# A change to a kernel

A Trainium2 kernel in Tile. Each change is traced through the code before it is run; then its result is given, and at the end why.

## The inputs

From the reference program:

~~~python
D_MODEL = 1024
BATCH = 1
SEQ = 512
DEPTH = 2
CHUNK = 64
Q_BLOCK = 128
N_A = DEPTH // 2
N_B = DEPTH - N_A
ALPHA = (2.0 * DEPTH) ** 0.25
BETA = (8.0 * DEPTH) ** -0.25
A_HEAD_DIM = 64
A_HEADS = D_MODEL // A_HEAD_DIM
LORA_W = 64
LORA_A = 64
LORA_G = 128
GN_EPS = 64e-5
B_HEAD_DIM = 64
B_HEADS = D_MODEL // (2 * B_HEAD_DIM)
SUBLN_EPS = 1e-5
REL_BUCKETS = 32
REL_MAX_DIST = 128
D_FF = 4 * D_MODEL
LN_EPS = 1e-5
kernel_name = "rwkv7_diffattn_yoco_deepnorm"
_drawn_inputs = setup_inputs
def setup_inputs(seed: int = 0) -> dict:
    key = jax.random.key(seed)
    ks = iter(jax.random.split(key, 40))
    d = D_MODEL
    f32 = jnp.float32
    def nrm(shape, s):
        return jax.random.normal(next(ks), shape, f32) * s
    x = jax.random.normal(next(ks), (BATCH, SEQ, d), f32)
    a_mu = jax.random.uniform(next(ks), (N_A, 6, d), f32)
    a_w_r = nrm((N_A, d, d), d ** -0.5)
    a_w_k = nrm((N_A, d, d), d ** -0.5)
    a_w_v = nrm((N_A, d, d), BETA * d ** -0.5)
    a_w_o = nrm((N_A, d, d), BETA * d ** -0.5)
    a_w0 = jax.random.uniform(next(ks), (N_A, d), f32, -6.0, 1.0)
    a_w1 = nrm((N_A, d, LORA_W), d ** -0.5)
    a_w2 = nrm((N_A, LORA_W, d), 0.5 * LORA_W ** -0.5)
    a_a0 = nrm((N_A, d), 0.1)
    a_a1 = nrm((N_A, d, LORA_A), d ** -0.5)
    a_a2 = nrm((N_A, LORA_A, d), 0.5 * LORA_A ** -0.5)
    a_g1 = nrm((N_A, d, LORA_G), d ** -0.5)
    a_g2 = nrm((N_A, LORA_G, d), LORA_G ** -0.5)
    a_k_k = 0.85 + nrm((N_A, d), 0.05)
    a_k_a = 1.0 + nrm((N_A, d), 0.05)
    a_r_k = nrm((N_A, A_HEADS, A_HEAD_DIM), 0.1)
    a_lnx_g = 1.0 + nrm((N_A, d), 0.05)
    a_lnx_b = nrm((N_A, d), 0.01)
    b_w_kv = jnp.concatenate([nrm((d, d), d ** -0.5), nrm((d, d), BETA * d ** -0.5)], axis=1)
    b_w_q = nrm((N_B, d, d), d ** -0.5)
    b_lam = nrm((N_B, 4, B_HEAD_DIM), 0.1)
    b_subln_g = 1.0 + nrm((N_B, 2 * B_HEAD_DIM), 0.05)
    b_w_o = nrm((N_B, d, d), BETA * d ** -0.5)
    rel_bias = nrm((REL_BUCKETS, B_HEADS), 0.5)
    mlp_w1 = nrm((DEPTH, d, D_FF), BETA * d ** -0.5)
    mlp_w2 = nrm((DEPTH, D_FF, d), BETA * D_FF ** -0.5)
    ln_g = 1.0 + nrm((DEPTH, 2, d), 0.05)
    ln_b = nrm((DEPTH, 2, d), 0.01)
    return {"x": x, "a_mu": a_mu, "a_w_r": a_w_r, "a_w_k": a_w_k, "a_w_v": a_w_v,
            "a_w_o": a_w_o, "a_w0": a_w0, "a_w1": a_w1, "a_w2": a_w2, "a_a0": a_a0,
            "a_a1": a_a1, "a_a2": a_a2, "a_g1": a_g1, "a_g2": a_g2, "a_k_k": a_k_k,
            "a_k_a": a_k_a, "a_r_k": a_r_k, "a_lnx_g": a_lnx_g, "a_lnx_b": a_lnx_b,
            "b_w_kv": b_w_kv, "b_w_q": b_w_q, "b_lam": b_lam, "b_subln_g": b_subln_g,
            "b_w_o": b_w_o, "rel_bias": rel_bias, "mlp_w1": mlp_w1, "mlp_w2": mlp_w2,
            "ln_g": ln_g, "ln_b": ln_b}
def setup_inputs(seed=0):
    import zlib
    import numpy as np
    out = dict(_drawn_inputs(seed))
    spreads = {}
    factors = {'a_w1': 8.0,
     'a_w2': 8.0,
     'a_a0': 6.934,
     'a_k_k': 20.461,
     'a_k_a': 5.46,
     'a_lnx_g': 5.964,
     'a_lnx_b': 34.443,
     'b_lam': 8.0,
     'b_subln_g': 4.683}
    for name, (base, spread) in spreads.items():
        noise = np.random.default_rng([zlib.crc32(name.encode()), seed]).standard_normal(out[name].shape)
        drawn = base * np.exp(spread * noise) if base else spread * noise
        out[name] = __import__('jax').numpy.asarray(drawn.astype(out[name].dtype))
    for name, factor in factors.items():
        out[name] = (out[name] * factor).astype(out[name].dtype)
    return out
~~~

## The kernel

This version passes the check below. Parts that the changes do not touch are left out, as marked.

~~~python
import math
from contextlib import ExitStack
import concourse.bass as bass
import concourse.tile as tile
from concourse import mybir
from concourse._compat import with_exitstack
F32 = mybir.dt.float32
F32R = mybir.dt.float32r
I32 = mybir.dt.int32
AF = mybir.ActivationFunctionType
ALU = mybir.AluOpType
AX = mybir.AxisListType
PSUM = bass.MemoryType.PSUM
DRAM = bass.MemoryType.DRAM
P = 128
D = 1024
T = 512
NT = T // P
NK = D // P
CH = 64
NCH = T // CH
HD = 64
NPAIR = 8
WCOL = 256
ALPHA = 4.0 ** 0.25
CDEC = math.exp(-0.5)
GN_EPS = 64e-5
LN_EPS = 1e-5
SUBLN_EPS = 1e-5
LAMBDA_INIT = 0.8 - 0.6 * math.exp(-0.3)
SCALE = HD ** -0.5
# ... lines 32 to 45 stand in the diff
        self.n = 0
    def pool(self, name, bufs=1, side=None, space=None, ctx=None):
        kw = {}
        if side is not None:
            kw["side"] = side
        if space is not None:
            kw["space"] = space
        if space is None:
            kw["reuse_waits"] = "tile"
        return (ctx or self.ctx).enter_context(self.tc.tile_pool(name=name, bufs=bufs, **kw))
    def t(self, pool, tag, shape, dt=F32, bufs=None):
        self.n += 1
        kw = {} if bufs is None else {"bufs": bufs}
        return pool.tile(list(shape), dt, tag=tag, name=f"{tag}_{self.n}", **kw)
    def mul(self, eng, out, in0, in1):
        return eng.tensor_tensor(out=out, in0=in0, in1=in1, op=ALU.mult)
    def rsqrt(self, pool, tag, v, shape, bufs=4):
        nc = self.nc
        y = self.t(pool, tag, shape, bufs=bufs)
        w = self.t(pool, tag, shape, bufs=bufs)
        nc.vector.tensor_scalar(out=y.bitcast(I32), in0=v.bitcast(I32), scalar1=-0.5,
                                scalar2=1597463007.0, op0=ALU.mult, op1=ALU.add)
        for _ in range(3):
            nc.vector.tensor_tensor(out=w, in0=y, in1=y, op=ALU.mult)
            nc.vector.scalar_tensor_tensor(out=w, in0=w, scalar=-0.5, in1=v, op0=ALU.mult, op1=ALU.mult)
            nc.vector.scalar_tensor_tensor(out=y, in0=w, scalar=1.5, in1=y, op0=ALU.add, op1=ALU.mult)
        return y
    def split(self, hi, lo, src, lo_eng=None):
        self.nc.scalar.copy(out=hi, in_=src)
        (lo_eng or self.nc.vector).tensor_tensor(out=lo, in0=src, in1=hi, op=ALU.subtract)
    def weight(self, src, lo_eng=None):
        hi = self.t(self.wp, "whi", [P, NK, WCOL], F32R)
        lo = self.t(self.wp, "wlo", [P, NK, WCOL], F32R)
        h = NK // 2
        for i in range(2):
            s = self.t(self.ws, "wst", [P, h, WCOL])
            self.nc.sync.dma_start(out=s.rearrange("p k c -> p (k c)"), in_=src[:, i * h * WCOL:(i + 1) * h * WCOL])
            self.split(hi[:, i * h:(i + 1) * h], lo[:, i * h:(i + 1) * h], s, lo_eng)
        return hi, lo
    def mm3(self, ps, lhs, rhs, first, last):
        (lh, ll), (rh, rl) = lhs, rhs
        mm = self.nc.tensor.matmul
        mm(ps, lh, rh, start=first, stop=False)
        mm(ps, lh, rl, start=False, stop=False)
        mm(ps, ll, rh, start=False, stop=last)
    def dbg(self, name, ap):
        d = self.a.get("dbg", {})
        if name in d:
            self.nc.sync.dma_start(out=d[name], in_=ap)
    def setup(self):
        nc, a = self.nc, self.a
        cp = self.pool("const")
        self.cp = cp
        self.cst = self.t(cp, "cst", [P, NCST])
        self.cv = self.t(cp, "cv", [P, NVEC, NK])
        nc.sync.dma_start(out=self.cv, in_=a["cvec"])
# ... lines 102 to 116 stand in the diff
            V.tensor_scalar(out=cka, in0=cv[:, V_KA, :], scalar1=-1.0, scalar2=1.0, op0=ALU.mult, op1=ALU.add)
            nka = self.t(lp, "nka", [P, NK])
            V.tensor_scalar_mul(nka, cv[:, V_KA, :], -1.0)
            nkk = self.t(lp, "nkk", [P, NK])
            V.tensor_scalar_mul(nkk, cv[:, V_KK, :], -1.0)
            self.hg = self.t(lp, "hg", [P, T])
# ... lines 123 to 148 stand in the diff
                                      in_=gd["ab"].rearrange("p h c t -> p (h c) t")[r0:r0 + 32, :, 32 * half:32 * half + 32])
            def inv(g):
                gd = grp[g]
                self.inverse(ip, nbD[g], gbD[g])
                for q in range(2):
# ... lines 154 to 288 stand in the diff
        self.acc = [self.t(rp, f"acc{i}", [P, D]) for i in range(NT)]
        self.xh = [self.t(rp, f"xh{i}", [P, 4, T], F32R) for i in range(2)]
        self.xl = [self.t(rp, f"xl{i}", [P, 4, T], F32R) for i in range(2)]
        for i in range(NT):
            nc.sync.dma_start(out=self.acc[i], in_=a["x"][i * P:(i + 1) * P, :])
        with ExitStack() as ph:
            yp = self.pool("yT", 1, ctx=ph)
            yhi, ylo = [], []
            for p in range(NPAIR):
                yt = self.t(yp, "yt", [P, NT, P], bufs=3)
                nc.sync.dma_start(out=yt.rearrange("p a b -> p (a b)"), in_=self.yD[p])
                hi = self.t(yp, "yh", [P, NT, P], F32R, bufs=NPAIR)
                lo = self.t(yp, "yl", [P, NT, P], F32R, bufs=NPAIR)
                self.split(hi, lo, yt)
                yhi.append(hi)
# ... lines 304 to 323 stand in the diff
                              d["ar"][hs, 4 * b + c].rearrange("p a t -> p (a t)"), start=True, stop=True)
# ... lines 325 to 341 stand in the diff
        if zero:
            self.nc.vector.memset(t[ru, 0], 0.0)
        return t
    def inverse(self, ip, nbD, gbD):
        nc = self.nc
        V = nc.vector
        NU = self.t(ip, "nu", [P, 32, 32])
        GU = self.t(ip, "gu", [P, 16, 32])
        nc.sync.dma_start(out=GU, in_=self.a["i32"])
        for r in range(2):
            nc.sync.dma_start(out=NU[64 * r:64 * r + 64], in_=nbD.rearrange("p f u s t -> (p f u) s t"))
        for s in range(31):
            n, m = 31 - s, s // 2 + 1
            tm = self.t(ip, "gtm", [P, 144], bufs=2)
            tmv = tm[:, 0:m * n].rearrange("p (i t) -> p i t", t=n)
            gv = GU[:, 0:m, s + 1:32]
            V.tensor_tensor(out=tmv, in0=GU[:, 0:m, s:s + 1].to_broadcast([P, m, n]),
                            in1=NU[:, s:s + 1, s + 1:32].to_broadcast([P, m, n]), op=ALU.mult)
            V.tensor_tensor(out=gv, in0=gv, in1=tmv, op=ALU.add)
        for r in range(2):
            nc.sync.dma_start(out=gbD.rearrange("p f u (j r) t -> r (p f u) j t", r=2)[r], in_=GU[64 * r:64 * r + 64])
    def elementwise(self, ep, lp, p, psA):
        nc, cst, cv = self.nc, self.cst, self.cv
        V, S, G, PE = nc.vector, nc.scalar, nc.gpsimd, nc.tensor
        cols = slice(p * P, (p + 1) * P)
        q = p % 2
        cvh, cka, nka, nkk = self.cc
        w2 = self.t(lp, "w2", [64, P], bufs=2)
        nc.sync.dma_start(out=w2, in_=self.a["w2"][:, cols])
        a2 = self.t(lp, "a2", [64, P], bufs=2)
        nc.sync.dma_start(out=a2, in_=self.a["a2"][:, cols])
        def c3(t):
            return t.rearrange("p (c t) -> p c t", t=CH)
        k32 = self.t(ep, "k32", [P, T], bufs=2)
        nc.sync.dma_start(out=k32, in_=self.kD[p])
        r32 = self.t(ep, "r32", [P, T], bufs=2)
        nc.sync.dma_start(out=r32, in_=self.rD[p])
# ... lines 379 to 405 stand in the diff
        V.tensor_tensor(out=k32, in0=k32, in1=av, op=ALU.mult)
# ... lines 407 to 422 stand in the diff
        V, S, PE = nc.vector, nc.scalar, nc.tensor
# ... lines 424 to 430 stand in the diff
        sv = d["sv"]
        cp = S.copy
        for h in range(2):
            PE.matmul(ch[R, 0, h, :], d["ra"][:, h, c, 0:CH], sv[:, 0, h, :], start=True, stop=True)
        cp(out=rs[R], in_=ch[R, 0])
        for h in range(2):
            PE.matmul(ch[R1, 1, h, :], gt[R1, 8 * h + c, :], rs[R1, h, :], start=True, stop=True)
        cp(out=sv[R1, 1], in_=ch[R1, 1])
        for h in range(2):
            PE.matmul(ch[R2, 0, h, :], ab[R1, h, c, 32:64], sv[R1, 1, h, :], start=True, stop=True)
        V.tensor_tensor(out=rs[R2], in0=ch[R2, 0], in1=rs[R2], op=ALU.add)
        for h in range(2):
            PE.matmul(ch[R2, 1, h, :], gt[R2, 8 * h + c, :], rs[R2, h, :], start=True, stop=True)
        cp(out=sv[R2, 1], in_=ch[R2, 1])
        nxt = None
# ... lines 446 to 466 stand in the diff
        cols = slice(p * P, (p + 1) * P)
# ... lines 468 to 478 stand in the diff
        V.tensor_tensor(out=y3, in0=y3, in1=m.unsqueeze(2).to_broadcast([P, 8, HD]), op=ALU.subtract)
        sq = self.t(yp, "gsq", [P, 8, HD], bufs=1)
        S.activation(out=sq, in_=y3, func=AF.Square)
        s2 = self.t(yp, "gs2", [P, 8], bufs=2)
        V.tensor_reduce(out=s2, in_=sq, axis=AX.X, op=ALU.add)
# ... lines 484 to 504 stand in the diff
            w = self.weight(w4[g])
            for tt in range(NT):
                ps = self.t(self.psA, "a", [P, T])
                for k in range(NK):
                    self.mm3(ps[:, 0:WCOL], (yhi[k][:, tt, :], ylo[k][:, tt, :]), (w[0][:, k, :], w[1][:, k, :]),
                             k == 0, k == NK - 1)
                o = self.acc[tt][:, g * WCOL:(g + 1) * WCOL]
                self.nc.vector.scalar_tensor_tensor(out=o, in0=o, scalar=ALPHA, in1=ps[:, 0:WCOL], op0=ALU.mult, op1=ALU.add)
    def ln(self, i, final=False):
        nc, a = self.nc, self.a
        V, S, G, PE = nc.vector, nc.scalar, nc.gpsimd, nc.tensor
        with self.tc.tile_pool(name=f"ln{i}", bufs=1, reuse_waits="tile") as lp:
            gb = self.t(lp, "gb", [P, 2, D])
            nc.sync.dma_start(out=gb[:, 0, :], in_=a["lng"][i:i + 1, :].to_broadcast([P, D]))
            nc.sync.dma_start(out=gb[:, 1, :], in_=a["lnb"][i:i + 1, :].to_broadcast([P, D]))
            for tt in range(NT):
                x = self.acc[tt]
                st = self.t(lp, "st", [P, 2, 6], bufs=2)
                for j in range(2):
                    V.bn_stats(out=st[:, j, :], in_=x[:, j * T:(j + 1) * T])
                mv = self.t(lp, "mv", [P, 2], bufs=2)
# ... lines 526 to 542 left out
    def proj_T(self, w, c0, ps):
        for k in range(NK):
            self.mm3(ps, (w[0][:, k, c0:c0 + P], w[1][:, k, c0:c0 + P]), self.xk(k), k == 0, k == NK - 1)
    def mlp(self, l):
        nc, a = self.nc, self.a
        V, S, G = nc.vector, nc.scalar, nc.gpsimd
        with ExitStack() as ph:
            hp = self.pool("h", 1, ctx=ph)
            for grp in range(4):
                hs = []
# ... lines 553 to 575 left out
    def attention(self):
        nc, a = self.nc, self.a
        V, S, G, PE = nc.vector, nc.scalar, nc.gpsimd, nc.tensor
        with ExitStack() as ph:
# ... lines 580 to 602 left out
            sg = self.t(ap, "sg", [P, P])
# ... lines 604 to 609 left out
            for g in range(4):
                wk = self.weight(a["kv"][g])
# ... lines 612 to 630 left out
                for f in range(2):
# ... lines 632 to 634 left out
                    src = bD[h, 256:512]
# ... lines 636 to 642 left out
                    ss = self.t(ap, "ss", [P, NT], bufs=2)
                    for qb in range(NT):
# ... lines 645 to 647 left out
                        for s in range(2):
                            hs = slice(64 * s, 64 * s + 64)
# ... lines 650 to 665 left out
                        pt = self.t(psT, "t", [P, NT, P])
# ... lines 667 to 678 left out
                    pt = self.t(psT, "t", [P, NT, P])
# ... lines 680 to 683 left out
                    hi = self.t(ap, "yh", [P, NT, P], F32R, bufs=NPAIR)
                    lo = self.t(ap, "yl", [P, NT, P], F32R, bufs=NPAIR)
# ... lines 686 to 690 left out
def trunk_kernel(ctx: ExitStack, tc: tile.TileContext, a):
    tr = Trunk(ctx, tc, a)
# ... lines 693 to 700 left out
def layout(inp):
    import numpy as np
    f = {k: np.asarray(v) for k, v in inp.items()}
    def cols(w):
        k, n = w.shape
        return np.ascontiguousarray(w.reshape(k // 1024, NK, P, n // WCOL, WCOL).transpose(0, 3, 2, 1, 4)
                                    ).reshape(k // 1024, n // WCOL, P, NK * WCOL)
    def chan(v):
        return v.reshape(-1, NK, P).transpose(2, 0, 1)
    o = {}
    x = f["x"][0]
    o["x"] = np.ascontiguousarray(x)
# ... lines 713 to 725 stand in the diff
    o["lng"], o["lnb"] = f["ln_g"].reshape(4, D), f["ln_b"].reshape(4, D)
    o["lam"], o["subg"], o["relb"] = f["b_lam"].reshape(1, 4 * HD), f["b_subln_g"], f["rel_bias"]
    rel = np.arange(640) - 511
    n = np.abs(rel)
    large = 8 + sum((n >= b).astype(np.int64) for b in (12, 16, 23, 32, 46, 64, 91))
    bucket = np.where(rel > 0, 16, 0) + np.where(n < 8, n, large)
    o["onehot"] = (np.arange(32)[:, None] == bucket[None, :]).astype(np.float32)
    p = np.arange(P)
    cst = np.zeros((P, NCST), np.float32)
    cst[:, C_ID:C_ID + P] = np.eye(P)
# ... lines 736 to 742 stand in the diff
    cst[:64, C_B2] = 1.0
    cst[64:, C_B2 + 1] = 1.0
    cst[:, C_SM:C_SM + T] = (np.arange(T) % CH != 0)[None, :]
    cst[:, C_J:C_J + P] = np.eye(P)[::-1]
    o["cst"] = cst
    i32 = np.eye(32, dtype=np.float32)
    o["i32"] = np.concatenate([np.broadcast_to(i32[r::2], (64, 16, 32)) for r in range(2)])
    return o
def build(inputs, dbg=None):
    import numpy as np
    import concourse.bacc as bacc
    nc = bacc.Bacc("TRN2", target_bir_lowering=False, num_devices=1)
    arrays, a = {}, {}
    for n, v in layout(inputs).items():
        v = np.ascontiguousarray(v)
        arrays[f"in_{n}"] = v
        a[n] = nc.dram_tensor(f"in_{n}", v.shape, mybir.dt.from_np(v.dtype), kind="ExternalInput").ap()
    a["out"] = nc.dram_tensor("out_0", (T, D), F32, kind="ExternalOutput").ap()
# ... lines 761 to 768 left out
~~~

## The check

Each version is built for the chip and then run in the instruction-level simulator with its race detector on. The run must end, and the outputs must be finite and agree with the reference within bounds. A version can fail by a data race, a semaphore race, a deadlock, NaN or inf, wrong values, a read of memory that it has not written, or a refusal by the build. The simulator fills memory that was never written with NaN and refuses most reads of bytes that still belong to an earlier tile. Tile gives a tile its slot at its first write; tiles of one tag take their slots in the order in which the code first writes them, while other ready work may be reordered; a deadlock over slots is found when the kernel is built.

## Change 1, to the kernel above

~~~diff
--- before.py
+++ after.py
@@ -32,14 +32,13 @@
 NEG = -1.0e30
 C_ID = 0
 C_MASK = 128
-C_I64 = 256
-C_SEL = 320
-C_B2 = 448
-C_SM = 450
-C_J = 962
-NCST = 962 + 128
-V_MU, V_W0, V_A0, V_KK, V_KA, V_RK = 0, 6, 7, 8, 9, 10
-NVEC = 11
+C_SEL = 256
+C_B2 = 384
+C_SM = 386
+C_J = 898
+NCST = 898 + 128
+V_MU, V_W0, V_A0, V_KK, V_KA, V_RK, V_LG, V_LB = 0, 6, 7, 8, 9, 10, 11, 12
+NVEC = 13
 class Trunk:
     def __init__(self, ctx, tc, a):
         self.ctx, self.tc, self.nc, self.a = ctx, tc, tc.nc, a
@@ -102,15 +101,39 @@
         nc.sync.dma_start(out=self.cst, in_=a["cst"])
         self.ident = self.cst[:, C_ID:C_ID + P]
         self.dr = self.pool("dr", space=DRAM)
+    def wunit(self, src, kh, lo_eng=None):
+        h = NK // 2
+        hi = self.t(self.wp, "whi", [P, h, WCOL], F32R)
+        lo = self.t(self.wp, "wlo", [P, h, WCOL], F32R)
+        s = self.t(self.ws, "wst", [P, h, WCOL])
+        self.nc.sync.dma_start(out=s.rearrange("p k c -> p (k c)"), in_=src[:, kh * h * WCOL:(kh + 1) * h * WCOL])
+        self.split(hi, lo, s, lo_eng)
+        return hi, lo
     def rwkv(self):
         nc, a, tc = self.nc, self.a, self.tc
         V, S, G, PE = nc.vector, nc.scalar, nc.gpsimd, nc.tensor
         cst, cv = self.cst, self.cv
+        self.kD = self.t(self.dr, "kD", [NPAIR, P, T])
+        self.rD = self.t(self.dr, "rD", [NPAIR, P, T])
+        self.vD = self.t(self.dr, "vD", [T, D])
+        self.rnD = self.t(self.dr, "rnD", [16, T])
+        nbD = self.t(self.dr, "nbD", [4, 2, 2, 16, 32, 32])
+        gbD = self.t(self.dr, "gbD", [4, 2, 2, 16, 32, 32])
+        self.yD = self.t(self.dr, "yD", [NPAIR, P, T])
+        self.psA = self.ctx.enter_context(tc.tile_pool(name="psA", bufs=2, space=PSUM))
+        psA = self.psA
         with ExitStack() as ph:
-            lc = ph.enter_context(ExitStack())
-            lp = self.pool("lora", 1, ctx=lc)
-            ip = self.pool("inv", 1, ctx=lc)
-            ep = self.pool("ew", 1, side="right", ctx=ph)
+            psE = self.pool("psE", 2, space=PSUM, ctx=ph)
+            psB = self.pool("psB", 4, space=PSUM, ctx=ph)
+            lp = self.pool("lora", 1, ctx=ph)
+            ip = self.pool("inv", 1, ctx=ph)
+            ep = self.pool("ew", 1, ctx=ph)
+            ar_ = self.pool("arena", 12, ctx=ph)
+            wx = ph.enter_context(ExitStack())
+            self.ws = self.pool("ws1", 2, side="right", ctx=wx)
+            self.wp = self.pool("wp1", 2, side="right", ctx=wx)
+            xc = wx.enter_context(ExitStack())
+            xp = self.pool("xp", 1, side="right", ctx=xc)
             cvh = self.t(lp, "cvh", [P, 2, NK])
             S.activation(out=cvh, in_=cv[:, V_W0:V_A0 + 1, :], func=AF.Copy, scale=0.5)
             cka = self.t(lp, "cka", [P, NK])
@@ -123,26 +146,103 @@
             self.hw = self.t(lp, "hw", [64, T])
             self.ha = self.t(lp, "ha", [64, T])
             self.cc = (cvh, cka, nka, nkk)
-            self.kD = self.t(self.dr, "kD", [NPAIR, P, T])
-            self.rD = self.t(self.dr, "rD", [NPAIR, P, T])
-            self.vD = self.t(self.dr, "vD", [T, D])
-            self.rnD = self.t(self.dr, "rnD", [16, T])
-            nbD = self.t(self.dr, "nbD", [4, 2, 2, 16, 32, 32])
-            gbD = self.t(self.dr, "gbD", [4, 2, 2, 16, 32, 32])
-            self.yD = self.t(self.dr, "yD", [NPAIR, P, T])
-            self.psA = self.ctx.enter_context(tc.tile_pool(name="psA", bufs=3, space=PSUM))
-            psA = self.psA
-            psB = self.pool("psB", 4, space=PSUM, ctx=lc)
-            grp = {}
-            def start(g, gp):
-                grp[g] = {"ab": self.t(gp, "ab", [P, 2, NCH, P]), "gt": self.t(gp, "gt", [P, 16, 32]),
-                          "pc": self.t(gp, "pc", [P, 2, NCH]), "gp": gp}
+            cvm = self.t(lp, "cvm", [P, 6, NK])
+            V.tensor_scalar(out=cvm, in0=cv[:, V_MU:V_MU + 6, :], scalar1=-1.0, scalar2=1.0, op0=ALU.mult, op1=ALU.add)
+            def big(shape, dt=F32):
+                return self.t(ar_, "big", shape, dt)
+            l1 = big([P, NK, 256])
+            xt = self.t(xp, "xt", [P, NK, T + 1])
+            V.memset(xt[:, :, 0:1], 0.0)
+            for c in range(4):
+                nc.sync.dma_start(out=xt[:, 2 * c:2 * c + 2, 1:T + 1], in_=a["xT"][:, 2 * c:2 * c + 2, :])
+                nc.sync.dma_start(out=l1[:, 2 * c:2 * c + 2, :], in_=a["l1"][:, 2 * c:2 * c + 2, :])
+            pw = self.t(psB, "ch", [P, T])
+            pa = self.t(psB, "ch", [P, T])
+            pg = self.t(psB, "ch", [P, T])
+            for c in range(NK):
+                x0 = xt[:, c, 1:T + 1]
+                xx = self.t(xp, "tmp", [P, T], bufs=4)
+                G.tensor_tensor(out=xx, in0=xt[:, c, 0:T], in1=x0, op=ALU.subtract)
+                for i, ps, c0, m in ((1, pw, 0, 64), (4, pa, 64, 64), (5, pg, 128, 128)):
+                    mx = self.t(xp, "tmp", [P, T], bufs=4)
+                    V.scalar_tensor_tensor(out=mx, in0=xx, scalar=cv[:, V_MU + i, c:c + 1], in1=x0,
+                                           op0=ALU.mult, op1=ALU.add)
+                    PE.matmul(ps[0:m, :], l1[:, c, c0:c0 + m], mx, start=(c == 0), stop=(c == NK - 1))
+            S.activation(out=self.hg, in_=pg, func=AF.Sigmoid)
+            S.activation(out=self.hw, in_=pw[0:64, :], func=AF.Tanh)
+            S.copy(out=self.ha, in_=pa[0:64, :])
+            def mix(i):
+                his = [big([P, 4, T], F32R) for _ in range(2)]
+                los = [big([P, 4, T], F32R) for _ in range(2)]
+                his = [his[c // 4][:, c % 4, :] for c in range(NK)]
+                los = [los[c // 4][:, c % 4, :] for c in range(NK)]
+                for c in range(NK):
+                    tmp = self.t(xp, "tmp", [P, T], bufs=4)
+                    S.activation(out=tmp, in_=xt[:, c, 1:T + 1], func=AF.Copy, scale=cvm[:, i, c:c + 1])
+                    V.scalar_tensor_tensor(out=tmp, in0=xt[:, c, 0:T], scalar=cv[:, V_MU + i, c:c + 1], in1=tmp,
+                                           op0=ALU.mult, op1=ALU.add)
+                    self.split(his[c], los[c], tmp)
+                return his, los
+            def proj_T(m, src):
+                ps = [self.t(psA, "a", [P, T]) for _ in range(2)]
+                for kh in range(2):
+                    w = self.wunit(src, kh, G)
+                    for h in range(2):
+                        for k in range(4):
+                            kk = 4 * kh + k
+                            self.mm3(ps[h], tuple(z[:, k, h * P:(h + 1) * P] for z in w), (m[0][kk], m[1][kk]),
+                                     kk == 0, kk == NK - 1)
+                return ps
+            mk = mix(2)
+            pss = self.t(psB, "ch", [P, T])
+            for g in range(4):
+                for h, ps in enumerate(proj_T(mk, a["wk"][g])):
+                    p = 2 * g + h
+                    ev = self.t(ip, "ev", [P, T], bufs=2)
+                    V.tensor_copy(out=ev, in_=ps)
+                    nc.sync.dma_start(out=self.kD[p], in_=ev)
+                    sq = self.t(xp, "tmp", [P, T], bufs=4)
+                    S.activation(out=sq, in_=ps, func=AF.Square, scale=cv[:, V_KK, p:p + 1])
+                    PE.matmul(pss[0:16, :], cst[:, C_SEL + 16 * p:C_SEL + 16 * p + 16], sq,
+                              start=(p == 0), stop=(p == NPAIR - 1))
+            mr = mix(0)
+            ss = self.t(ip, "nu", [16, T])
+            V.tensor_scalar_max(ss, pss[0:16, :], 1e-24)
+            rn = self.rsqrt(ip, "ev", ss, [16, T], 2)
+            nc.sync.dma_start(out=self.rnD, in_=rn)
+            def r_proj(g):
+                for h, ps in enumerate(proj_T(mr, a["wr"][g])):
+                    ev = self.t(ip, "ev", [P, T], bufs=2)
+                    S.copy(out=ev, in_=ps)
+                    nc.sync.dma_start(out=self.rD[2 * g + h], in_=ev)
+            def v_proj(g):
+                ps = [self.t(psA, "a", [P, 2, WCOL]) for _ in range(2)]
+                for kh in range(2):
+                    w = self.wunit(a["wv"][g], kh, G)
+                    for tt in range(NT):
+                        for k in range(4):
+                            kk = 4 * kh + k
+                            self.mm3(ps[tt // 2][:, tt % 2, :], (mv[0][kk][:, tt * P:(tt + 1) * P], mv[1][kk][:, tt * P:(tt + 1) * P]),
+                                     (w[0][:, k, :], w[1][:, k, :]), kk == 0, kk == NK - 1)
+                for i in range(2):
+                    vr = self.t(ip, "ev", [P, 2, WCOL], bufs=2)
+                    S.copy(out=vr, in_=ps[i])
+                    nc.sync.dma_start(out=self.vD[2 * i * P:(2 * i + 2) * P, g * WCOL:(g + 1) * WCOL].rearrange("(b p) c -> p b c", p=P),
+                                      in_=vr)
+            grp, el = {}, {}
+            def start(g):
+                grp[g] = {"ab": big([P, 2, NCH, P]), "ra": [big([P, 2, NCH, P]) for _ in range(2)],
+                          "nat": big([P, 2, NCH, P]), "gt": self.t(lp, "gt", [P, 16, 32], bufs=3),
+                          "pc": self.t(lp, "gpc", [P, 2, NCH], bufs=3)}
             def elem(p):
-                grp[p // 2][p % 2] = self.elementwise(ep, lp, p, psA)
+                el[p] = self.elementwise(ep, lp, p, psE)
             def amat(p):
                 g, q = p // 2, p % 2
+                if q == 0:
+                    start(g)
                 gd = grp[g]
-                self.amat(gd["gp"], psA, q, gd)
+                gd[q] = el[p]
+                self.amat(psE, q, gd)
                 for half in range(2):
                     r0 = 64 * q + 32 * half
                     nc.sync.dma_start(out=nbD[g, q, half].rearrange("u s t -> s u t"),
@@ -154,135 +254,47 @@
                     for half in range(2):
                         r0 = 64 * q + 32 * half
                         nc.sync.dma_start(out=gd["gt"][r0:r0 + 32], in_=gbD[g, q, half].rearrange("u s t -> s u t"))
-            def step(g, c, cm, yp):
+            r_proj(0)
+            elem(0)
+            r_proj(1)
+            mv = mix(3)
+            xc.close()
+            cm = self.pool("cm", 1, side="right", ctx=wx)
+            elem(1)
+            v_proj(0)
+            amat(0)
+            amat(1)
+            inv(0)
+            r_proj(2)
+            r_proj(3)
+            def step(g, c):
                 gd = grp[g]
                 for q in range(2):
                     if c == 0:
-                        gd[q]["yr"] = self.t(yp, "yr", [P, NT, P], bufs=4)
+                        gd[q]["yr"] = self.t(cm, "yr", [P, NT, P], bufs=4)
                         gd[q]["sv"] = self.vload(cm, 0, 2 * g + q, True)
                     self.chunk(psB, cm, c, g, q, gd)
-            xc = lc.enter_context(ExitStack())
-            with ExitStack() as p1:
-                self.ws = self.pool("ws1", 3, side="right", ctx=p1)
-                self.wp = self.pool("wp1", 2, side="right", ctx=p1)
-                xp = self.pool("xp", 1, ctx=xc)
-                mp = self.pool("mix", 13, side="right", ctx=p1)
-                cvm = self.t(xp, "cvm", [P, 6, NK])
-                V.tensor_scalar(out=cvm, in0=cv[:, V_MU:V_MU + 6, :], scalar1=-1.0, scalar2=1.0, op0=ALU.mult, op1=ALU.add)
-                l1 = self.t(xp, "l1", [P, NK, 256])
-                xt = self.t(xp, "xt", [P, NK, T + 1])
-                V.memset(xt[:, :, 0:1], 0.0)
-                for c in range(4):
-                    nc.sync.dma_start(out=xt[:, 2 * c:2 * c + 2, 1:T + 1], in_=a["xT"][:, 2 * c:2 * c + 2, :])
-                    nc.sync.dma_start(out=l1[:, 2 * c:2 * c + 2, :], in_=a["l1"][:, 2 * c:2 * c + 2, :])
-                pw = self.t(psB, "ch", [P, T])
-                pa = self.t(psB, "ch", [P, T])
-                pg = self.t(psB, "ch", [P, T])
-                for c in range(NK):
-                    x0 = xt[:, c, 1:T + 1]
-                    xx = self.t(xp, "tmp", [P, T], bufs=5)
-                    G.tensor_tensor(out=xx, in0=xt[:, c, 0:T], in1=x0, op=ALU.subtract)
-                    for i, ps, c0, m in ((1, pw, 0, 64), (4, pa, 64, 64), (5, pg, 128, 128)):
-                        mx = self.t(xp, "tmp", [P, T], bufs=5)
-                        V.scalar_tensor_tensor(out=mx, in0=xx, scalar=cv[:, V_MU + i, c:c + 1], in1=x0,
-                                               op0=ALU.mult, op1=ALU.add)
-                        PE.matmul(ps[0:m, :], l1[:, c, c0:c0 + m], mx, start=(c == 0), stop=(c == NK - 1))
-                S.activation(out=self.hg, in_=pg, func=AF.Sigmoid)
-                S.activation(out=self.hw, in_=pw[0:64, :], func=AF.Tanh)
-                S.copy(out=self.ha, in_=pa[0:64, :])
-                def mix(i):
-                    his, los = [], []
-                    for c in range(NK):
-                        tmp = self.t(xp, "tmp", [P, T], bufs=5)
-                        S.activation(out=tmp, in_=xt[:, c, 1:T + 1], func=AF.Copy, scale=cvm[:, i, c:c + 1])
-                        V.scalar_tensor_tensor(out=tmp, in0=xt[:, c, 0:T], scalar=cv[:, V_MU + i, c:c + 1], in1=tmp,
-                                               op0=ALU.mult, op1=ALU.add)
-                        hi = self.t(mp, "mh", [P, T], F32R)
-                        lo = self.t(mp, "ml", [P, T], F32R)
-                        self.split(hi, lo, tmp)
-                        his.append(hi)
-                        los.append(lo)
-                    return his, los
-                def proj_T(m, w, c0, ps):
-                    for k in range(NK):
-                        self.mm3(ps, (w[0][:, k, c0:c0 + P], w[1][:, k, c0:c0 + P]), (m[0][k], m[1][k]),
-                                 k == 0, k == NK - 1)
-                mk = mix(2)
-                pss = self.t(psB, "y", [P, T], bufs=1)
+            def early(p):
+                elem(p)
+                amat(p)
+            def fin(g):
+                for q in range(2):
+                    self.finish(cm, lp, psE, 2 * g + q, grp[g][q])
+            early(2)
+            early(3)
+            v_proj(1)
+            inv(1)
+            v_proj(2)
+            v_proj(3)
+            plan = {4: [lambda: early(4)],
+                    5: [lambda: early(5)], 6: [lambda: inv(2)], 8: [lambda: fin(0), lambda: early(6)],
+                    9: [lambda: early(7)], 10: [lambda: inv(3)], 12: [lambda: fin(1)], 16: [lambda: fin(2)], 20: [lambda: fin(3)]}
+            for st in range(21):
+                for f in plan.get(st, []):
+                    f()
                 for g in range(4):
-                    w = self.weight(a["wk"][g], G)
-                    for h in range(2):
-                        p = 2 * g + h
-                        ps = self.t(self.psA, "a", [P, T])
-                        proj_T(mk, w, h * P, ps)
-                        ev = self.t(ip, "ev", [P, T], bufs=2)
-                        V.tensor_copy(out=ev, in_=ps)
-                        nc.sync.dma_start(out=self.kD[p], in_=ev)
-                        sq = self.t(xp, "sq", [P, T], bufs=2)
-                        S.activation(out=sq, in_=ps, func=AF.Square, scale=cv[:, V_KK, p:p + 1])
-                        PE.matmul(pss[0:16, :], cst[:, C_SEL + 16 * p:C_SEL + 16 * p + 16], sq,
-                                  start=(p == 0), stop=(p == NPAIR - 1))
-                ss = self.t(ip, "nu", [16, T])
-                V.tensor_scalar_max(ss, pss[0:16, :], 1e-24)
-                rn = self.rsqrt(ip, "ev", ss, [16, T], 2)
-                nc.sync.dma_start(out=self.rnD, in_=rn)
-                mr = mix(0)
-                def r_proj(g):
-                    w = self.weight(a["wr"][g], G)
-                    for h in range(2):
-                        ps = self.t(psA, "a", [P, T])
-                        proj_T(mr, w, h * P, ps)
-                        ev = self.t(ip, "ev", [P, T], bufs=2)
-                        S.copy(out=ev, in_=ps)
-                        nc.sync.dma_start(out=self.rD[2 * g + h], in_=ev)
-                def v_proj(g):
-                    w = self.weight(a["wv"][g], G)
-                    for tt in range(NT):
-                        ps = self.t(psA, "a", [P, T])
-                        for k in range(NK):
-                            self.mm3(ps[:, 0:WCOL], (mv[0][k][:, tt * P:(tt + 1) * P], mv[1][k][:, tt * P:(tt + 1) * P]),
-                                     (w[0][:, k, :], w[1][:, k, :]), k == 0, k == NK - 1)
-                        vr = self.t(ip, "ev", [P, WCOL], bufs=2)
-                        S.copy(out=vr, in_=ps[:, 0:WCOL])
-                        nc.sync.dma_start(out=self.vD[tt * P:(tt + 1) * P, g * WCOL:(g + 1) * WCOL], in_=vr)
-                for g in range(4):
-                    r_proj(g)
-                mv = mix(3)
-                xc.close()
-                spA = self.pool("spA", 1, ctx=lc)
-                start(0, spA)
-                elem(0)
-                v_proj(0)
-                amat(0)
-                elem(1)
-                v_proj(1)
-                amat(1)
-                inv(0)
-                v_proj(2)
-                v_proj(3)
-            with ExitStack() as p2:
-                yp = self.pool("ycp", 1, side="right", ctx=p2)
-                cm = self.pool("cm", 1, side="right", ctx=p2)
-                spC = self.pool("spC", 1, side="right", ctx=p2)
-                spB = self.pool("spB", 1, side="right", ctx=p2)
-                def early(p):
-                    elem(p)
-                    amat(p)
-                def fin(g):
-                    for q in range(2):
-                        self.finish(yp, lp, psA, 2 * g + q, grp[g][q])
-                start(1, spB)
-                start(2, spC)
-                plan = {0: [lambda: early(2)], 1: [lambda: early(3)], 2: [lambda: inv(1)], 4: [lambda: early(4)],
-                        5: [lambda: early(5)], 6: [lambda: inv(2)], 8: [lambda: fin(0), lambda: start(3, spA), lambda: early(6)],
-                        9: [lambda: early(7)], 10: [lambda: inv(3)], 12: [lambda: fin(1)], 16: [lambda: fin(2)], 20: [lambda: fin(3)]}
-                for st in range(21):
-                    for f in plan.get(st, []):
-                        f()
-                    for g in range(4):
-                        if 0 <= st - 4 * g < NCH:
-                            step(g, st - 4 * g, cm, yp)
-            lc.close()
+                    if 0 <= st - 4 * g < NCH:
+                        step(g, st - 4 * g)
         rp = self.pool("res", 1)
         self.ws = self.pool("ws", 4, side="right")
         self.wp = self.pool("wp", 2, side="right")
@@ -304,20 +316,20 @@
                 ylo.append(lo)
             self.outproj(a["wo"], yhi, ylo)
         self.ln(0)
-    def amat(self, sp, psA, q, gd):
+    def amat(self, psA, q, gd):
         nc, cst = self.nc, self.cst
         PE = nc.tensor
         d = gd[q]
         ru, rv = slice(64 * q, 64 * q + 64), slice(64 - 64 * q, 128 - 64 * q)
-        ra = self.t(sp, "ra", [P, 2, NCH, P], bufs=2)
-        nat = self.t(sp, "nat", [P, 2, NCH, HD], bufs=2)
+        ra = gd["ra"][q]
+        nat = gd["nat"][:, q]
         mask = cst[:, C_MASK:C_MASK + P].unsqueeze(1).to_broadcast([P, 4, P])
         for h in range(2):
             hs = slice(64 * h, 64 * h + 64)
             nc.sync.dma_start(out=ra[ru, h], in_=d["ar"][hs].rearrange("p c a t -> p c (a t)"))
             nc.sync.dma_start(out=gd["pc"][ru, h], in_=d["pc"][hs])
             for b in range(2):
-                ps = self.t(psA, "a", [P, 4, P])
+                ps = self.t(psA, "e", [P, 4, P])
                 cs = slice(4 * b, 4 * b + 4)
                 for c in range(4):
                     PE.matmul(ps[:, c, :], d["bk"][hs, 4 * b + c].rearrange("p a t -> p (a t)"),
@@ -325,17 +337,16 @@
                 nc.vector.tensor_tensor(out=gd["ab"][ru, h, cs, :], in0=ps[ru], in1=mask[ru], op=ALU.mult)
                 nc.scalar.copy(out=ra[rv, h, cs, :], in_=ps[rv])
                 self.mul(nc.gpsimd, ra[rv, h, cs, :], ra[rv, h, cs, :], mask[rv])
-        for h in range(2):
-            hs = slice(64 * h, 64 * h + 64)
-            ps = self.t(psA, "a", [P, NCH, HD])
-            for c in range(NCH):
-                PE.matmul(ps[:, c, :], d["bk"][hs, c].rearrange("p a t -> p (a t)"), d["dg"][hs, c], start=True, stop=True)
-            nc.scalar.copy(out=nat[:, h], in_=ps)
+        for b in range(2):
+            ps = self.t(psA, "e", [P, 4, P])
+            for c in range(4):
+                PE.matmul(ps[:, c, :], d["bk"][:, 4 * b + c].rearrange("p a t -> p (a t)"), d["dg"][:, 4 * b + c], start=True, stop=True)
+            nc.scalar.copy(out=nat[:, 4 * b:4 * b + 4], in_=ps)
         d["ra"], d["nat"] = ra, nat
     def vload(self, sp, c, p, zero=False):
         rv = slice(64 - 64 * (p % 2), 128 - 64 * (p % 2))
         ru = slice(64 * (p % 2), 64 * (p % 2) + 64)
-        t = self.t(sp, "uv", [P, 2, 2, HD], bufs=10)
+        t = self.t(sp, "uv", [P, 2, 2, HD], bufs=9)
         src = self.vD[c * CH:(c + 1) * CH, p * P:(p + 1) * P]
         for i in range(2):
             self.nc.sync.dma_start(out=t[rv, i].rearrange("p h d -> p (h d)"), in_=src)
@@ -379,27 +390,27 @@
         rnb = self.t(ep, "rnb", [P, T], bufs=2)
         for h in range(2):
             nc.sync.dma_start(out=rnb[64 * h:64 * h + 64], in_=self.rnD[2 * p + h:2 * p + h + 1, :].to_broadcast([64, T]))
-        ps = self.t(psA, "a", [P, T])
+        ps = self.t(psA, "e", [P, T])
         PE.matmul(ps, w2, self.hw, start=True, stop=True)
         sg = self.t(ep, "t1", [P, T])
         S.activation(out=sg, in_=ps, func=AF.Tanh, bias=cvh[:, 0, p:p + 1], scale=0.5)
         V.tensor_scalar(out=sg, in0=sg, scalar1=0.5, scalar2=0.5, op0=ALU.mult, op1=ALU.add)
-        cs = self.t(ep, "cs", [P, T])
+        cs = sg
         V.tensor_tensor_scan(cs, cst[:, C_SM:C_SM + T], sg, 0.0, ALU.mult, ALU.add)
         E1 = self.t(ep, "e1", [P, NCH, CH + 1])
         V.memset(E1[:, :, 0:1], 1.0)
         S.activation(out=E1[:, :, 1:CH + 1], in_=c3(cs), func=AF.Exp, scale=-CDEC)
         Ei = self.t(ep, "ei", [P, T])
         S.activation(out=Ei, in_=cs, func=AF.Exp, scale=CDEC)
-        ps = self.t(psA, "a", [P, T])
+        ps = self.t(psA, "e", [P, T])
         PE.matmul(ps, a2, self.ha, start=True, stop=True)
         av = self.t(ep, "av", [P, T])
         S.activation(out=av, in_=ps, func=AF.Tanh, bias=cvh[:, 1, p:p + 1], scale=0.5)
         V.tensor_scalar(out=av, in0=av, scalar1=-0.5, scalar2=-0.5, op0=ALU.mult, op1=ALU.add)
         V.scalar_tensor_tensor(out=rnb, in0=k32, scalar=nkk[:, p:p + 1], in1=rnb, op0=ALU.mult, op1=ALU.mult)
-        ar = self.t(ep, "ar", [P, NCH, 2, CH], bufs=2)
+        ar = self.t(ep, "ar", [P, NCH, 2, CH], bufs=1)
         self.mul(G, ar[:, :, 0, :], c3(rnb), E1[:, :, 0:CH])
-        bk = self.t(ep, "bk", [P, NCH, 2, CH], bufs=2)
+        bk = self.t(ep, "bk", [P, NCH, 2, CH], bufs=1)
         self.mul(G, rnb, rnb, av)
         V.tensor_tensor(out=bk[:, :, q, :], in0=c3(rnb), in1=c3(Ei), op=ALU.mult)
         V.tensor_scalar(out=av, in0=av, scalar1=nka[:, p:p + 1], scalar2=cka[:, p:p + 1], op0=ALU.mult, op1=ALU.add)
@@ -407,16 +418,16 @@
         V.tensor_tensor(out=bk[:, :, 1 - q, :], in0=c3(k32), in1=c3(Ei), op=ALU.mult)
         V.tensor_tensor(out=ar[:, :, 1, :], in0=c3(r32), in1=E1[:, :, 1:CH + 1], op=ALU.mult)
         V.scalar_tensor_tensor(out=r32, in0=r32, scalar=cv[:, V_RK, p:p + 1], in1=k32, op0=ALU.mult, op1=ALU.mult)
-        pb = self.t(psA, "a", [P, NT, 2])
+        pb = self.t(psA, "e", [P, NT, 2])
         for tt in range(NT):
             PE.matmul(pb[:, tt, :], r32[:, tt * P:(tt + 1) * P], cst[:, C_B2:C_B2 + 2], start=True, stop=True)
         bon = self.t(ep, "bon", [P, NT, 2], bufs=4)
         V.tensor_copy(out=bon, in_=pb)
         pc = self.t(ep, "pc", [P, NCH], bufs=4)
         V.tensor_copy(out=pc.unsqueeze(2), in_=E1[:, :, CH:CH + 1])
-        dg = self.t(ep, "dg", [P, NCH, HD], bufs=2)
-        self.mul(G, dg, pc.unsqueeze(2).to_broadcast([P, NCH, HD]),
-                 cst[:, C_I64:C_I64 + HD].unsqueeze(1).to_broadcast([P, NCH, HD]))
+        dg = self.t(ep, "dg", [P, NCH, P])
+        self.mul(G, dg, pc.unsqueeze(2).to_broadcast([P, NCH, P]),
+                 self.ident.unsqueeze(1).to_broadcast([P, NCH, P]))
         return {"ar": ar, "bk": bk, "dg": dg, "pc": pc, "bon": bon}
     def chunk(self, psB, cm, c, g, q, gd):
         nc = self.nc
@@ -424,7 +435,7 @@
         ab, gt, pc = gd["ab"], gd["gt"], gd["pc"]
         d = gd[q]
         last = c == NCH - 1
-        ch = self.t(psB, "ch", [P, 3, 2, HD])
+        ch = self.t(psB, "ch", [P, 4, 2, HD])
         rs = self.t(cm, "rs", [P, 2, HD], bufs=6)
         R = slice(64 * q, 64 * q + 64)
         R1, R2 = slice(64 * q, 64 * q + 32), slice(64 * q + 32, 64 * q + 64)
@@ -446,21 +457,21 @@
         if not last:
             nxt = self.vload(cm, c + 1, 2 * g + q)
             for h in range(2):
-                PE.matmul(ch[R, 2, h, :], d["nat"][:, h, c, :], sv[:, 1, h, :], start=True, stop=True)
+                PE.matmul(ch[R, 2, h, :], d["nat"][:, c, 64 * h:64 * h + 64], sv[:, 1, h, :], start=True, stop=True)
             if c:
-                sp_ = self.t(cm, "sps", [P, 2, HD], bufs=4)
-                self.mul(nc.gpsimd, sp_[R], sv[R, 0], pc[R, :, c:c + 1].to_broadcast([64, 2, HD]))
-                V.tensor_tensor(out=nxt[R, 0], in0=ch[R, 2], in1=sp_[R], op=ALU.add)
+                for h in range(2):
+                    V.scalar_tensor_tensor(out=nxt[R, 0, h, :], in0=sv[R, 0, h, :], scalar=pc[R, h, c:c + 1], in1=ch[R, 2, h, :],
+                                           op0=ALU.mult, op1=ALU.add)
             else:
                 V.tensor_copy(out=nxt[R, 0], in_=ch[R, 2])
         y = slice(64 * (c % 2), 64 * (c % 2) + 64)
-        py = self.t(psB, "y", [P, 2, HD], bufs=1)
+        py = ch[:, 3]
         for h in range(2):
             PE.matmul(py[y, h, :], d["ra"][:, h, c, CH:2 * CH], sv[:, 0, h, :], start=True, stop=False)
             PE.matmul(py[y, h, :], ab[R, h, c, CH:2 * CH], sv[R, 1, h, :], start=False, stop=True)
         S.copy(out=d["yr"][y, c // 2, :], in_=py[y].rearrange("p h d -> p (h d)"))
         d["sv"] = nxt
-    def finish(self, yp, lp, psA, p, d):
+    def finish(self, yp, lp, psE, p, d):
         nc, a = self.nc, self.a
         yr, bon = d["yr"], d["bon"]
         V, S, G, PE = nc.vector, nc.scalar, nc.gpsimd, nc.tensor
@@ -468,11 +479,11 @@
         g2 = self.t(lp, "g2", [P, P], bufs=2)
         nc.sync.dma_start(out=g2, in_=a["g2"][:, cols])
         y3 = yr.rearrange("p t (h d) -> p (t h) d", d=HD)
-        vr = self.t(yp, "vr", [P, NT, P], bufs=2)
+        vr = self.t(yp, "vr", [P, NT, P], bufs=1)
         nc.sync.dma_start(out=vr, in_=self.vD[:, cols].rearrange("(t p) d -> p t d", p=P))
-        lg = self.t(yp, "lgb", [P, 2, P], bufs=2)
-        nc.sync.dma_start(out=lg[:, 0, :], in_=a["lnxg"][:, cols].to_broadcast([P, P]))
-        nc.sync.dma_start(out=lg[:, 1, :], in_=a["lnxb"][:, cols].to_broadcast([P, P]))
+        v3 = vr.rearrange("p t (h d) -> p (t h) d", d=HD)
+        b3 = bon.rearrange("p t h -> p (t h)").unsqueeze(2).to_broadcast([P, 8, HD])
+        self.mul(G, v3, v3, b3)
         m = self.t(yp, "gm", [P, 8], bufs=2)
         V.tensor_reduce(out=m, in_=y3, axis=AX.X, op=ALU.add)
         V.tensor_scalar_mul(m, m, 1.0 / HD)
@@ -484,21 +495,18 @@
         V.tensor_scalar(out=s2, in0=s2, scalar1=1.0 / HD, scalar2=GN_EPS, op0=ALU.mult, op1=ALU.add)
         rs = self.rsqrt(yp, "gr", s2, [P, 8])
         V.tensor_tensor(out=y3, in0=y3, in1=rs.unsqueeze(2).to_broadcast([P, 8, HD]), op=ALU.mult)
-        self.mul(G, yr, yr, lg[:, 0:1, :].to_broadcast([P, NT, P]))
-        v3 = vr.rearrange("p t (h d) -> p (t h) d", d=HD)
-        b3 = bon.rearrange("p t h -> p (t h)").unsqueeze(2).to_broadcast([P, 8, HD])
-        self.mul(G, v3, v3, b3)
-        G.tensor_tensor(out=vr, in0=vr, in1=lg[:, 1:2, :].to_broadcast([P, NT, P]), op=ALU.add)
-        V.tensor_tensor(out=yr, in0=yr, in1=vr, op=ALU.add)
-        pg = self.t(psA, "a", [P, NT, P])
-        for tt in range(NT):
-            PE.matmul(pg[:, tt, :], self.hg[:, tt * P:(tt + 1) * P], g2, start=True, stop=True)
-        V.tensor_tensor(out=yr, in0=yr, in1=pg, op=ALU.mult)
-        pt = self.t(psA, "a", [P, NT, P])
+        pt = self.t(psE, "e", [P, NT, P])
         for tt in range(NT):
             PE.transpose(pt[:, tt, :], yr[:, tt, :], self.ident)
         yt = self.t(yp, "gsq", [P, NT, P], bufs=1)
-        S.copy(out=yt, in_=pt)
+        S.activation(out=yt, in_=pt, func=AF.Identity, scale=self.cv[:, V_LG, p:p + 1], bias=self.cv[:, V_LB, p:p + 1])
+        pv = self.t(psE, "e", [P, NT, P])
+        for tt in range(NT):
+            PE.transpose(pv[:, tt, :], vr[:, tt, :], self.ident)
+        V.tensor_tensor(out=yt, in0=yt, in1=pv, op=ALU.add)
+        pg = self.t(psE, "e", [P, NT, P])
+        PE.matmul(pg.rearrange("p a b -> p (a b)"), g2, self.hg, start=True, stop=True)
+        V.tensor_tensor(out=yt, in0=yt, in1=pg, op=ALU.mult)
         nc.sync.dma_start(out=self.yD[p], in_=yt.rearrange("p a b -> p (a b)"))
     def outproj(self, w4, yhi, ylo):
         for g in range(4):
@@ -713,13 +721,12 @@
     o["xT"] = np.ascontiguousarray(x.T.reshape(NK, P, T).transpose(1, 0, 2))
     o["cvec"] = np.ascontiguousarray(np.concatenate(
         [chan(f["a_mu"][0]), chan(f["a_w0"]), chan(f["a_a0"]), chan(f["a_k_k"]), chan(f["a_k_a"]),
-         chan(f["a_r_k"].reshape(1, D))], axis=1))
+         chan(f["a_r_k"].reshape(1, D)), chan(f["a_lnx_g"]), chan(f["a_lnx_b"])], axis=1))
     l1 = np.concatenate([f["a_w1"][0], f["a_a1"][0], f["a_g1"][0]], axis=1)
     o["l1"] = np.ascontiguousarray(l1.reshape(NK, P, 256).transpose(1, 0, 2))
     o["w2"], o["a2"], o["g2"] = f["a_w2"][0], f["a_a2"][0], f["a_g2"][0]
     for n, m in (("wr", "a_w_r"), ("wk", "a_w_k"), ("wv", "a_w_v"), ("wo", "a_w_o")):
         o[n] = cols(f[m][0])[0]
-    o["lnxg"], o["lnxb"] = f["a_lnx_g"], f["a_lnx_b"]
     o["kv"], o["q"], o["wo2"] = cols(f["b_w_kv"])[0], cols(f["b_w_q"][0])[0], cols(f["b_w_o"][0])[0]
     o["m1"] = np.stack([cols(w)[0] for w in f["mlp_w1"]])
     o["m2"] = np.stack([cols(w) for w in f["mlp_w2"]])
@@ -736,7 +743,6 @@
     s = p[:, None] % 64
     t = p[None, :] % 64
     cst[:, C_MASK:C_MASK + P] = np.where(p[None, :] < 64, s < t, s <= t)
-    cst[:, C_I64:C_I64 + 64] = (s == np.arange(64)[None, :])
     for q in range(8):
         for h in range(2):
             cst[64 * h:64 * h + 64, C_SEL + 16 * q + 2 * q + h] = 1.0
~~~

### Trace

1. Hunks in order.
- Constants: `C_I64` goes; `V_LG`, `V_LB` join `cv`.
- `wunit` loads half a weight, tags "whi", "wlo", "wst".
- `rwkv` pools: psA 2, psE 2, psB 4 in PSUM; "arena" with 12 slots, tag "big"; ws1 2, wp1 2.
- The LoRA, `mix` and `proj_T` code moves up; `v_proj` packs two token blocks in one `[P, 2, WCOL]` PSUM tile; `start` takes "big" tiles.
- New program order and `plan`.
- `amat`: `ra`, `nat` from `gd`; tag "e"; `nat` is `[P, NCH, P]` per q.
- `vload`: "uv" from 10 to 9 slots.
- `elementwise`: tag "e", `cs = sg`, "ar" and "bk" at `bufs=1`, "dg" `[P, NCH, P]` with the pool's single slot.
- `chunk`: `ch` is `[P, 4, 2, HD]`, `py = ch[:, 3]`, "sps" removed.
- `finish`: gain, bias and gate applied after the transpose.
- `layout`: lnx vectors move into `cvec`.

2. Constants. `C_SEL` 256 to 384, `C_B2` 384 to 386, `C_SM` 386 to 898, `C_J` 898 to 1026 = `NCST`. `cvec` has 6 + 5 + 2 = 13 rows = `NVEC`. The ranges meet without overlap.

3. PSUM. psA "a" 2, psE "e" 2, psB "ch" 4 give 8 banks; tag "y" is gone. `ch` is 4 × 2 × 64 × 4 = 2048 bytes, one bank. `pw`, `pa`, `pg`, `pss` are the first four "ch" tiles, one slot each. The count fits exactly.

4. Program order after `mr = mix(0)`: `r_proj(0)`, `elem(0)`, `r_proj(1)`, `mv = mix(3)`, `elem(1)`, `v_proj(0)`, `amat(0)`, `amat(1)`, `inv(0)`, `r_proj(2)`, `r_proj(3)`. So `elem(1)` stands before `amat(0)`.

5. Tags "ar", "bk", "dg". Is each tile of `elem(0)` released before `elem(1)` needs the slot? Pool `ep` is `self.pool("ew", 1, ctx=ph)`. `elem(0)` writes `ar` (`self.mul(G, ar[:, :, 0, :], ...)`), `bk` (`V.tensor_tensor(out=bk[:, :, q, :], ...)`) and `dg`, each taking the only slot of its tag. Their readers are in `amat(0)`: the DMA from `d["ar"][hs]` and the matmuls on `d["bk"]`, `d["ar"]`, `d["dg"]`. The writes of `ar`, `bk`, `dg` in `elem(1)` therefore wait for the matmuls of `amat(0)`. Ready work may be reordered, so this alone is no cycle; it depends on what `amat(0)` needs.

6. Tag "e", two slots, first writes in code order. `elem(0)` has e0 (w2), e1 (a2), e2 (`pb`). `elem(1)` has e3, e4, e5 (`pb`). `amat(0)` has e6 to e9 for (h, b), then e10 and e11 for `nat`. Does `amat(0)` need anything from `elem(1)`? e6 must be first written after e5. e5 is written by `PE.matmul(pb[:, tt, :], r32[...], ...)`, which needs `V.scalar_tensor_tensor(out=r32, in0=r32, ..., in1=k32)`. That instruction overwrites `r32`.

7. The line before it is `V.tensor_tensor(out=ar[:, :, 1, :], in0=c3(r32), in1=E1[:, :, 1:CH + 1], ...)`, which reads the old `r32` and writes `ar` of pair 1. The overwrite of `r32` must follow this read, as a write-after-read on one tile, on any schedule. The chain is then:
- e6, first matmul of `amat(0)`, comes after the first write of e5.
- The first write of e5 needs the new `r32` of pair 1.
- The new `r32` waits for the write of `ar[:, :, 1, :]` of pair 1.
- That write needs the single "ar" slot, held by `ar` of pair 0.
- `ar` of pair 0 is released only after the matmuls into e6 to e9 have read `d["ar"][hs, 4 * b + c]`.
The chain returns to its start. No reordering breaks it, since each link is a data dependence, a slot release or the first-write order of one tag. This is a deadlock over slots, found at build. In the passing code "ar" had two slots and `amat(0)` stood before `elem(1)`; both are removed here.

8. Tag "big", 12 slots. `l1` 1, `mk` 4, `mr` 4 make 9; `l1` and `mk` are released after the LoRA and K matmuls. `mv` 4 joins `mr` 4, and `start(0)` adds `ab`, two `ra`, `nat`: 12. `r_proj(2)` and `r_proj(3)` take no "big" tile and free `mr`, so `start(1)` gets four slots. `mv` is freed by `v_proj(3)` before `start(2)` at st = 4. `start(3)` at st = 8 reuses group 0, whose last chunk ran at st = 7. This tag forms no cycle.

9. Tags "a", "whi", "wlo". `proj_T` holds both "a" slots and two weight units in two slots; the evacuations through "ev" follow directly. `early(p)` runs `elem(p)` then `amat(p)`, so single slots serve pairs 2 to 7. Only the pair 0 and 1 ordering is crossed.

10. `v_proj` accumulation. `ps[0][:, 0, :]` (tt = 0) and `ps[0][:, 1, :]` (tt = 1) share one 2 KiB bank on all four quadrants. At kh = 0, tt = 0 starts with `kk == 0` and runs kk 0 to 3. Then tt = 1 starts with `kk == 0`. The Trainium skill, in "PSUM — Partial Sum Buffer", states that a second start in the same bank and quadrant clears the first group's written-bits, so that group's next matmul overwrites. At kh = 1, tt = 0, kk = 4 has `start=False` and overwrites the sum of kk 0 to 3. On a chip, token blocks 0 and 2 of V lose half their contraction: finite wrong values, met only at run time.

11. `chunk`. `py[y, h]` closes its two-matmul group before the next h starts, and the other regions of `ch` are single matmuls, so cleared bits cost nothing. The new `scalar_tensor_tensor` has SBUF inputs `sv[R]` and `pc[R]` at the same partition and one PSUM input. `nat[:, c, 64 * h:64 * h + 64]` equals the old per-head product, as `dg` is diagonal over 128 channels.

12. `finish`. After the transpose, channels lie on partitions, so `cv[:, V_LG, p:p + 1]` is the correct per-partition scale. `g2` as `lhsT` with `self.hg` gives `[128, 512]`, channel by token, one bank. `pg` can take the slot of `pt`, released by the activation. The algebra matches the old order.

13. SBUF space. The arena is 12 × 8 KiB = 96 KiB, and `xp` about 24 KiB, ws1 8, wp1 16. Some tiles stand in lines left out, so an exact total cannot be formed.

14. Weighing. The cycle of step 7 rests on printed lines, holds on every schedule and is met at build. The fault of step 10 is also certain but needs a run, so it ranks second. A space refusal is only possible. The forecast is that the build stops on the deadlock between "ar" and "e".

Verdict before the run: it deadlocks (chance of passing: 2 in 100).

### Result

The version deadlocked.

~~~text
DeadlockException: Deadlock detected!
Tile gu_341_1684 (needed by I-1685, InstDMACopy from kernel.py::361) is waiting for a slot of tag 'gu' of pool 'inv' (bufs=1); all of that tag's slots are held by gu_226_1124.
Tile g2_713_3759 (needed by I-3760, InstDMACopy from kernel.py::480) is waiting for a slot of tag 'g2' of pool 'lora' (bufs=2); all of that tag's slots are held by g2_556_2953, g2_567_2997.
Tile e1_285_1380 (needed by I-1381, InstMemset from kernel.py::401) is waiting for a slot of tag 'e1' of pool 'ew' (bufs=1); all of that tag's slots are held by e1_187_869.
Tile rnb_311_1476 (needed by I-1477, InstDMACopy from kernel.py::392) is waiting for a slot of tag 'rnb' of pool 'ew' (bufs=2); all of that tag's slots are held by rnb_184_860, rnb_282_1371.
Tile k32_309_1472 (needed by I-1473, InstDMACopy from kernel.py::387) is waiting for a slot of tag 'k32' of pool 'ew' (bufs=2); all of that tag's slots are held by k32_182_856, k32_280_1367.
Tile w2_421_2235 (needed by I-2236, InstDMACopy from kernel.py::381) is waiting for a slot of tag 'w2' of pool 'lora' (bufs=2); all of that tag's slots are held by w2_278_1363, w2_307_1468.
Tile a2_422_2237 (needed by I-2238, InstDMACopy from kernel.py::383) is waiting for a slot of tag 'a2' of pool 'lora' (bufs=2); all of that tag's slots are held by a2_279_1365, a2_308_1470.
Tile r32_310_1474 (needed by I-1475, InstDMACopy from kernel.py::389) is waiting for a slot of tag 'r32' of pool 'ew' (bufs=2); all of that tag's slots are held by r32_183_858, r32_281_1369.
Tile ar_191_880 (needed by I-881, InstTensorTensor from kernel.py::60) is waiting for a slot of tag 'ar' of pool 'ew' (bufs=1); all of that tag's slots are held by ar_152_715.
Tile dg_196_899 (needed by I-900, InstTensorTensor from kernel.py::60) is waiting for a slot of tag 'dg' of pool 'ew' (bufs=1); all of that tag's slots are held by dg_157_734.
[cut]
~~~

## Trying a fix

Step 7 found this: ar_191 of `elem(1)` waits for ar_152 of `elem(0)`, and dg_196 for dg_157; the other visible waiters queue behind, and the message is cut. `amat(0)` must precede `elem(1)`. Step 10's `v_proj` overwrite stands too: finish each bank's groups one after another.

~~~diff
--- before.py
+++ after.py
@@ -218,11 +218,10 @@
             def v_proj(g):
                 ps = [self.t(psA, "a", [P, 2, WCOL]) for _ in range(2)]
-                for kh in range(2):
-                    w = self.wunit(a["wv"][g], kh, G)
-                    for tt in range(NT):
-                        for k in range(4):
-                            kk = 4 * kh + k
-                            self.mm3(ps[tt // 2][:, tt % 2, :], (mv[0][kk][:, tt * P:(tt + 1) * P], mv[1][kk][:, tt * P:(tt + 1) * P]),
-                                     (w[0][:, k, :], w[1][:, k, :]), kk == 0, kk == NK - 1)
+                ws = [self.wunit(a["wv"][g], kh, G) for kh in range(2)]
+                for tt in range(NT):
+                    for kk in range(NK):
+                        w = ws[kk // 4]
+                        self.mm3(ps[tt // 2][:, tt % 2, :], (mv[0][kk][:, tt * P:(tt + 1) * P], mv[1][kk][:, tt * P:(tt + 1) * P]),
+                                 (w[0][:, kk % 4, :], w[1][:, kk % 4, :]), kk == 0, kk == NK - 1)
                 for i in range(2):
                     vr = self.t(ip, "ev", [P, 2, WCOL], bufs=2)
@@ -261,7 +260,7 @@
             xc.close()
             cm = self.pool("cm", 1, side="right", ctx=wx)
-            elem(1)
             v_proj(0)
             amat(0)
+            elem(1)
             amat(1)
             inv(0)
~~~

Pair 0 now releases "ar", "bk" and "dg" before pair 1 first writes "e". No pool grows. `v_proj` holds both slots of "whi" and "wlo", which fit, and each token block sums completely before its neighbour starts. The main risks are the single "vr" slot against the four "bon" slots, where one free "e" slot should suffice, the tight SBUF total, and the groups of `py` sharing the bank of `ch`. Passing is somewhat more likely than not. Chance of passing: 66 in 100.

The patched version passed the check.

The run confirms that the build now orders every instruction and that the values agree; the patched version was not run on a chip. Both hunks cure their faults. The try says that pair 0 releases "ar", "bk" and "dg" before pair 1 first writes "e", which is more than the order gives: the first writes of pair 0's "e" tiles now precede those of pair 1, so `amat(0)` can run to its end without pair 1, but the last matmuls that read `bk` and `dg` may still come after pair 1's first "e" write. The first hunk gives up streaming in `v_proj`: both weight units stay held until the last token block, where one start per bank could have kept the half-weight order. It was not tested alone, so the fault of the old grouping was not observed.

## Why change 1 failed

The check's rule decides the deadlock: tiles of one tag are first written in code order, and a slot is taken at the first write. Before the change, "ar", "bk" and "dg" had `bufs=2`, and `amat(0)` stood before `elem(1)`. For `v_proj`, the Trainium skill's "PSUM — Partial Sum Buffer" has a start clear written-bits, not data, over the bank; a finished sum therefore survives its neighbour's start. Before the change each token block had its own PSUM tile.

On a chip. The build stops while the instructions are being ordered, so no program exists and nothing reaches a chip.

The trace in hindsight. Step 7 decided it: the chain through `r32` and `pb` to the "e" tiles of `amat(0)`. The message confirms the "ar" and "dg" waits of step 5; in the part shown it does not name the "e" link, which rests on the code. Step 13 left the SBUF total open because of left-out lines; the patched version has the same pools and passed, which settles that they fit. Step 10's fault was never run by itself: the deadlock hid it, and the patched version no longer has it, since each group is complete before the next one in its bank starts.

To carry over. When a change cuts a tag's slots, or reorders the calls that produce and consume its tiles, follow what each release waits for. With k slots, the readers of tile n must not wait, through data or through the slots or first-write order of another tag, for work that itself needs tile n+k while all the tag's other slots stay held. Code order alone does not settle this: a reader that stands after the first write of tile n+k is safe if no such chain leads back to that write, and no manual schedule, barrier, reused pool or control-flow block does either.
